# A change to a kernel

A Trainium2 kernel in raw Bass. Each change is traced through the code before it is run; then its result is given, and at the end why.

## The inputs

From the reference program:

~~~python
D_MODEL = 2048
BATCH = 1
SEQ = 256
DEPTH = 2
MIX = D_MODEL
HALF = MIX // 2
HEAD_DIM = 128
N_HEADS = HALF // HEAD_DIM
POOL_WINDOWS = (2, 4, 8, 16)
POOL_GROUPS = len(POOL_WINDOWS)
POOL_GW = HALF // POOL_GROUPS
MOBA_BLOCK = 256
MOBA_TOPK = 3
MOBA_Q_CHUNK = 64
DSA_TOPK_MAX = 256
DSA_IDX_HEADS = 8
DSA_IDX_DIM = 64
DSA_Q_CHUNK = 128
CONV_WIDTH = 31
N_EVEN = (DEPTH + 1) // 2
N_ODD = DEPTH // 2
EVEN_WIDTHS = (HALF, HALF, HALF, HALF, MIX)
EVEN_IN = 4 * HALF + MIX
ODD_WIDTHS = (HALF, HALF, HALF, DSA_IDX_HEADS * DSA_IDX_DIM, DSA_IDX_HEADS, DSA_IDX_DIM, HALF, HALF, MIX)
ODD_IN = 5 * HALF + DSA_IDX_HEADS * DSA_IDX_DIM + DSA_IDX_HEADS + DSA_IDX_DIM + MIX
EPS = 1e-6
NEG_INF = -1e30
kernel_name = 'hybrid_pool_moba_dsa_conformer_trunk'
_drawn_inputs = setup_inputs
def setup_inputs(seed: int = 0) -> dict:
    key = jax.random.key(seed)
    ks = jax.random.split(key, 18)
    f32 = jnp.float32
    def nrm(k, shape, s):
        return jax.random.normal(k, shape, f32) * s
    return {
        'x': nrm(ks[0], (BATCH, SEQ, D_MODEL), 1.0),
        'c': nrm(ks[1], (BATCH, D_MODEL), 1.0),
        'norm_g': 1.0 + nrm(ks[2], (DEPTH, D_MODEL), 0.02),
        'ada_w': nrm(ks[3], (DEPTH, D_MODEL, 3 * D_MODEL), 0.5 * D_MODEL ** -0.5),
        'ada_b': nrm(ks[4], (DEPTH, 3 * D_MODEL), 0.02),
        'w_out': nrm(ks[5], (DEPTH, MIX, D_MODEL), MIX ** -0.5),
        'ev_w_in': nrm(ks[6], (N_EVEN, D_MODEL, EVEN_IN), D_MODEL ** -0.5),
        'pool_w': nrm(ks[7], (N_EVEN, POOL_GROUPS, POOL_GW, POOL_GW), POOL_GW ** -0.5),
        'pool_scale': 1.0 + nrm(ks[8], (N_EVEN, HALF), 0.1),
        'moba_qn': 1.0 + nrm(ks[9], (N_EVEN, HEAD_DIM), 0.02),
        'moba_kn': 1.0 + nrm(ks[10], (N_EVEN, HEAD_DIM), 0.02),
        'od_w_in': nrm(ks[11], (N_ODD, D_MODEL, ODD_IN), D_MODEL ** -0.5),
        'dsa_qn': 1.0 + nrm(ks[12], (N_ODD, HEAD_DIM), 0.02),
        'dsa_kn': 1.0 + nrm(ks[13], (N_ODD, HEAD_DIM), 0.02),
        'conv_w': nrm(ks[14], (N_ODD, CONV_WIDTH, HALF), CONV_WIDTH ** -0.5),
        'conv_b': nrm(ks[15], (N_ODD, HALF), 0.02),
        'conv_ln_g': 1.0 + nrm(ks[16], (N_ODD, HALF), 0.02),
        'conv_ln_b': nrm(ks[17], (N_ODD, HALF), 0.02),
    }
def setup_inputs(seed=0):
    import zlib
    import numpy as np
    out = dict(_drawn_inputs(seed))
    spreads = {}
    factors = {'norm_g': 5.089,
     'ada_b': 2.986,
     'pool_scale': 3.602,
     'moba_qn': 8.0,
     'moba_kn': 8.0,
     'dsa_qn': 8.0,
     'dsa_kn': 8.0,
     'conv_b': 8.0,
     'conv_ln_g': 8.0,
     'conv_ln_b': 8.0}
    for name, (base, spread) in spreads.items():
        noise = np.random.default_rng([zlib.crc32(name.encode()), seed]).standard_normal(out[name].shape)
        drawn = base * np.exp(spread * noise) if base else spread * noise
        out[name] = __import__('jax').numpy.asarray(drawn.astype(out[name].dtype))
    for name, factor in factors.items():
        out[name] = (out[name] * factor).astype(out[name].dtype)
    return out
~~~

## The kernel

This version passes the check below. Parts that the changes do not touch are left out, as marked.

~~~python
from contextlib import ExitStack
import concourse.bass as bass
from concourse import mybir
F32 = mybir.dt.float32
F32R = mybir.dt.float32r
ALU = mybir.AluOpType
ACT = mybir.ActivationFunctionType
AX_X = mybir.AxisListType.X
P = 128
D_MODEL = 2048
SEQ = 256
HALF = D_MODEL // 2
KC = D_MODEL // P
HC = HALF // P
# ... lines 15 to 23 left out
KEYS = P + SEQ
U0, Q0, V0, G0, O0 = 0, 8, 24, 32, 48
AB1, QI1, KW1, Q1, V1, G1, O1 = 64, 80, 84, 85, 101, 109, 125
N_SLABS = 141
AHEAD = 2
K0, K1 = Q0 + 8, Q1 + 8
PIECE = 1024
UNITS = D_MODEL // P
GROUP = 4
FIRST = 4 * UNITS
PIECES = [("h", 0, 0), ("h", 0, 1), ("h", 0, 2), ("h", 0, 3), ("h", 1, 0), ("h", 1, 1), ("gate", 0, 0),
          ("gate", 0, 1), ("h", 1, 2), ("h", 1, 3), ("gate", 1, 0), ("gate", 1, 1)]
UNIT_RATES = ((10, 34, 2), (34, 45, 1), (45, 47, 2), (47, 48, 1), (48, 62, 2),
# ... lines 37 to 42 stand in the diff
C_NORM = C_C + KC
C_ADAB = C_NORM + 2 * KC
C_PSC = C_ADAB + len(PIECES) * HC
C_QK = C_PSC + HC
C_CW = C_QK + 4
C_CB = C_CW + HC * CONV_WIDTH
C_LG = C_CB + HC
C_LB = C_LG + HC
N_PAR = C_LB + HC
def shift_col(layer, j):
    return HC * H_PIECE[layer][j // GROUP] + 4 * (j % GROUP // 2) + 2 + j % 2
def units_at(w):
    first = 4 * UNITS
# ... lines 56 to 60 left out
def conv_plan():
    ops = [(2 * m + s, k) for m in range(HC // 2) for k in range(CONV_WIDTH) for s in range(2)]
    plan, n = {}, 0
    for w0, w1, taps in ((72, 86, 7), (86, 94, 8), (94, 98, 3), (98, 101, 8), (101, 102, 4), (102, 104, 7),
                         (104, 106, 4), (106, 110, 6)):
        for w in range(w0, w1):
            plan[w] = ops[n:n + taps]
            assert all(w > max(AB1 + 2 * j + 1, AB1 + WIDE[1] - 1) for j, _ in plan[w])
# ... lines 69 to 71 left out
def build(nc, xT, params, pool_w, w_slabs, ada_units, x1_dram, outT):
    ctx = ExitStack()
    with ctx:
        def sb(name, shape, dt=F32):
            return ctx.enter_context(nc.sbuf_tensor(name, shape, dt))
        def sem(name):
            return ctx.enter_context(nc.semaphore(name))
# ... lines 79 to 82 left out
        acc = sb("acc", [P, 2, PIECE])
        hhi = sb("hhi", [P, KC, SEQ], F32R)
        hlo = sb("hlo", [P, KC, SEQ], F32R)
        both_g = sb("both_g", [P, KC, 2, SEQ], F32R)
        ghi, glo = both_g[:, :, 0, :], both_g[:, :, 1, :]
# ... lines 88 to 105 left out
        cact = sb("cact", [P, KC])
        tab = sb("tab", [P, 1])
        ctmp = sb("ctmp", [P, KC])
        mod = sb("mod", [P, len(PIECES) * HC])
        hgain = sb("hgain", [P, KC])
        st = sb("st", [P, 5, 2 * KC])
        rr = sb("rr", [P, 2 * KC])
        nm = sb("nm", [P, 2, QT])
        ls = sb("ls", [P, 2, QT])
        rl = sb("rl", [P, 2, QT])
        m8 = sb("m8", [P, QT, 8])
        wi = sb("wi", [P, QT, IDX_HEADS])
        lnh = sb("lnh", [P, 2 * HC])
# ... lines 119 to 124 stand in the diff
        VX = V[:].rearrange("p a (b t) -> p (a b) t", t=SEQ)
        KT = X[:, HC:2 * HC, :].rearrange("p a t -> p (a t)").rearrange("p (q n) -> p q n", q=QT)
        PW = V[:].rearrange("p a (b c) -> p (a b) c", c=512).rearrange("p g (k n) -> p g k n", k=2)
        poolA, poolB = (t[:].rearrange("p a b -> p (a b)")[:, 0:2 * (SEQ + 16)].rearrange("p (c t) -> p c t", c=2)
                        for t in (SP, PTs))
        par_in, x_in, pw_in = sem("par_in"), sem("x_in"), sem("pw_in")
        raw_in = [sem(f"raw_in{i}") for i in range(4)]
        y_in = [sem(f"y_in{i}") for i in range(2)]
        ada_in = [sem(f"ada_in{i}") for i in range(8)]
        hi_done = sem("hi_done")
        lo_done = sem("lo_done")
        pe_half = sem("pe_half")
        z_free = [sem(f"z_free{i}") for i in range(2)]
        ada_done = sem("ada_done")
        acc_zero = sem("acc_zero")
# ... lines 140 to 145 stand in the diff
        dve_seq = sem("dve_seq")
        act_seq = sem("act_seq")
        sq_done = sem("sq_done")
        stat_done = sem("stat_done")
        var_ready = sem("var_ready")
        root_done = sem("root_done")
        diag_ready = sem("diag_ready")
        spread = sem("spread")
        rr_ready = sem("rr_ready")
        r_copied = sem("r_copied")
        q_read = sem("q_read")
        s_read = sem("s_read")
        xr_done = sem("xr_done")
# ... lines 159 to 173 left out
        pv_done, o_copied = sem("pv_done"), sem("o_copied")
# ... lines 175 to 183 left out
        def run(eng, w0, w1, step):
            with eng.Fori(0, (w1 - w0) // 2) as t:
                step(w0, t)
                step(w0 + 1, t)
            if (w1 - w0) % 2:
                step(w1 - 1, None)
# ... lines 190 to 208 left out
        def x_written(eng, layer, count):
            last = (O0, O1)[layer] + count - 1
# ... lines 211 to 220 left out
        def load_spare(eng):
            eng.wait_ge(ada_done, FIRST + 4)
# ... lines 223 to 225 left out
        def load_slab(eng, w, t):
            for half in range(2):
# ... lines 228 to 237 left out
                k0 = K0 if w < V0 else K1
                if k0 <= w < k0 + HC:
                    second = (w - k0) % 2
                    k = 8 * second + 4 * half
                    eng.dma_start(raw[:, slot].rearrange("p (a k) n -> p a (k n)", a=2),
                                  w_slabs[bass.ds(now(w - second, t), 2), :, k:k + 4, :]
                                  .rearrange("a p k n -> p a (k n)")).then_inc(raw_in[slot], 16)
                    continue
                eng.dma_start(raw[:, slot], w_slabs[bass.ds(now(w, t), 1), :, 8 * half:8 * half + 8, :]
                              .rearrange("a p k n -> p (a k) n")).then_inc(raw_in[slot], 16)
        @block.sync
        def _(sp):
            sp.sem_inc(lo_done, 4 + 2 * UNSPLIT)
            sp.sem_inc(ada_done, 4)
            sp.dma_start(par[:], params).then_inc(par_in, 16)
            def load_units(n, count, t):
                for u in range(count):
                    unit = n + u if t is None else n + u + 4 * t
                    if n >= FIRST:
                        sp.wait_ge(ada_done, unit + 1)
                    elif unit >= 8:
                        sp.wait_ge(ada_done, unit - 3)
                    sp.dma_start(unit_at(n + u), ada_units[bass.ds(unit, 1)].rearrange("a p n -> p (a n)"))\
# ... lines 261 to 263 left out
            def load_halves(p):
                for n in range(UNITS):
                    unit, half, u = UNITS * p + n, n // 8, n % 8
                    sp.wait_ge(ada_done, unit - 3)
                    sp.dma_start(unit_at(unit).rearrange("p (a n) -> p a n", a=2),
                                 ada_units[UNITS * p + 2 * u:UNITS * p + 2 * u + 2, :,
                                           PIECE // 2 * half:PIECE // 2 * (half + 1)]
                                 .rearrange("a p n -> p a n")).then_inc(ada_in[unit_slot(unit)], 16)
            load_units(6, 2 * UNITS - 6, None)
            load_halves(2)
            load_units(3 * UNITS, UNITS, None)
# ... lines 275 to 285 left out
            for w0, w1 in ((13, 14), (14, 22), (22, 34), (34, 48), (48, 62), (62, 72),
                           (72, 91), (91, 99), (99, 110), (110, 125), (125, 131),
                           (131, 132), (132, N_SLABS - AHEAD)):
# ... lines 289 to 291 left out
                else:
                    run(sp, w0, w1, step)
# ... lines 294 to 299 left out
        def _(pool):
            n = [0]
            def own(ins):
                n[0] += 1
                ins.then_inc(pool_self, 1)
                pool.wait_ge(pool_self, n[0])
            pool.memset(acc[:, 0, :], 0.0).then_inc(acc_zero, 1)
            pool.memset(acc[:, 1, :], 0.0).then_inc(acc_zero, 1)
            pool.memset(tab[:], 1.0).then_inc(const, 1)
            pool.memset(ones[:], 1.0).then_inc(const, 1)
            own(pool.memset(ident[:], 0.0))
            pool.affine_select(out=ident[:], in_=ident[:], compare_op=ALU.not_equal, fill=1.0, base=0,
                               pattern=[[-1, P]], channel_multiplier=1).then_inc(const, 1)
            pool.memset(U[:, :, 0:PAD], 0.0).then_inc(const, 1)
            pool.iota(rc[:], pattern=[[1, 16]], base=1, channel_multiplier=0,
                      allow_small_or_imprecise_dtypes=True).then_inc(const, 1)
            for c0, c1, q0 in ((0, P, 0), (P, KEYS, P)):
                own(pool.iota(D[:, c0:c1], pattern=[[1, c1 - c0]], base=-q0, channel_multiplier=-1,
# ... lines 318 to 325 stand in the diff
                for h in heads:
                    a = HC * layer + h
                    if a >= 2:
                        pool.wait_ge(s_added, a - 1)
                    pool.tensor_scalar(DS[:, a % 2, :], mask[:], 2.0 ** -(h + 1), None, ALU.mult)\
                        .then_inc(ds_ready, 1)
            def load_x(layer, m):
                src = xT if layer == 0 else x1_dram
                if m >= 2:
                    pool.wait_ge(pv_done, HC * (layer + 1))
                    out = VX[:, 4 * (m - 2):4 * (m - 1), :]
                elif layer == 0:
                    pool.wait_ge(d_ready, 4)
# ... lines 339 to 343 left out
            def add_square(j):
                pool.wait_ge(sq_done, KC + j + 1)
                if j == 0:
                    own(pool.tensor_copy(squares, T[:, 0, :]))
                else:
                    own(pool.tensor_tensor(squares, squares, T[:, j % 2, :], ALU.add))
                pool.sem_inc(stat_done, 1)
            def store_x(layer, m):
                x_written(pool, layer, 4 * (m + 1))
                pool.dma_start((x1_dram if layer == 0 else outT)[:, 4 * m:4 * m + 4, :],
                               X[:, 4 * m:4 * m + 4, :]).then_inc(store[m], 16)
            clear(2)
            clear(3)
# ... lines 357 to 366 stand in the diff
            load_x(0, 3)
            own(pool.memset(PTs[:, 0, :], 0.0))
            for c0, c1, q0 in ((0, P, 0), (P, KEYS, P)):
# ... lines 370 to 380 stand in the diff
                store_x(0, m)
            clear(10)
            store_x(0, 3)
            clear(11)
            pool.wait_ge(z_free[KW1 % 2], KW1 // 2 + 2)
            pool.dma_start(KI[IDX_DIM:2 * IDX_DIM, :], KW[0:IDX_DIM, :]).then_inc(ki_in, 16)
            pool.wait_ge(mask_ready, 1)
            slopes(1)
            for m in range(4):
                pool.wait_ge(store[m], 16)
            load_x(1, 2)
# ... lines 392 to 397 stand in the diff
                pool.wait_ge(store[m], 32)
        @block.scalar
        def _(act):
            act.sem_inc(pe_half, 4)
            act.sem_inc(hi_done, 2 * UNSPLIT)
            n = [0]
            def own(ins):
                n[0] += 1
                ins.then_inc(act_seq, 1)
                act.wait_ge(act_seq, n[0])
            def hi(w, t, halves=(0, 1)):
                for half in halves:
                    slot = half_slot(w, half)
# ... lines 411 to 427 left out
            def full_h(chunks):
                for j in chunks:
                    col = shift_col(0, j)
                    act.wait_ge(xr_done, j + 1)
                    act.activation(X[:, j, :], X[:, j, :], ACT.Identity, bias=mod[:, col:col + 1])\
                       .then_inc(h_done, 1)
                    act.wait_ge(h_done, j + 1)
                    act.activation(hhi[:, j, :], X[:, j, :], ACT.Copy).then_inc(hhi_done, 1)
            def upper_h(layer, chunks):
                for j in chunks:
                    col = shift_col(layer, j)
                    act.wait_ge(xr_done, KC * layer + j + 1)
                    act.activation(hhi[:, j, :], X[:, j, :], ACT.Identity, bias=mod[:, col:col + 1])\
# ... lines 441 to 444 left out
            def evict_qk(w, t, q0, kind, layer):
                product(w, t)
                gain = qgain[:, layer:layer + 1] if kind == "q" else 1.0
                act.activation(X[:, bass.ds(now(w, t) - q0, 1), :].rearrange("p a t -> p (a t)"),
# ... lines 449 to 478 left out
            def round_gated(w, t, g0, layer):
                c = now(w, t) - g0
                act.wait_ge(gated, KC * layer + c + 1)
                act.activation(ghi[:, bass.ds(c, 1), :].rearrange("p a t -> p (a t)"), SG[:, w % 2, :],
# ... lines 483 to 487 left out
            def attend(layer, i):
# ... lines 489 to 505 left out
                if 0 <= i - 2 < HC:
                    a = HC * layer + i - 2
                    act.wait_ge(pv_done, a + 1)
                    act.activation(X[:, i - 2, :], O[:, 0:SEQ], ACT.Copy).then_inc(o_copied, 1)
                if 0 <= i < HC:
                    a = HC * layer + i
                    act.wait_ge(max_done, a + 1)
                    for q, (c0, c1) in enumerate(((0, P), (P, KEYS))):
                        e = act.activation(SP[:, a % 2, c0:c1], SP[:, a % 2, c0:c1], ACT.Exp,
# ... lines 515 to 526 left out
            for l in range(2):
                own(act.activation(qgain[:, l:l + 1], par[:, C_QK + 2 * l:C_QK + 2 * l + 1], ACT.Copy,
# ... lines 529 to 542 left out
            for c0, c1, slabs in ((0, 2, (2,)), (2, 4, (3, 4)), (4, 8, (5, 6)), (8, 10, (7,)), (10, 12, (8, 9))):
                full_h(range(c0, c1))
# ... lines 545 to 569 left out
            for w in range(K0, V0):
# ... lines 571 to 574 left out
            for w in range(V0, G0 + 5):
                hi(w + AHEAD, None)
                if w < G0:
                    evict_v(w, V0, 0)
                else:
                    tanh_gate(w, None, G0, 0)
                if w == V0:
                    pool_evict(3)
                    root(1, 2 * KC)
                attend(0, w - V0 - 3)
# ... lines 585 to 587 left out
            run(act, 38, O0, lambda w, t: step_g(w, t, G0, 0))
            def square_new(j, t):
                w = O0 + j
                act.wait_ge(z_free[w % 2], bank_uses(w, t) + 2)
                act.wait_ge(stat_done, KC + now(j, t) - 1)
                act.activation(T[:, j % 2, :], flat(X[:, bass.ds(now(j, t), 1), :]), ACT.Square)\
                   .then_inc(sq_done, 1)
            def step_o0(w, t):
                hi(w + AHEAD, t, (0,))
                square_new(w - O0 - 1, t)
                hi(w + AHEAD, t, (1,))
            round_gated(O0 - 1, None, G0, 0)
            hi(O0 + AHEAD, None)
            step_o0(49, None)
            run(act, 50, AB1 - 2, step_o0)
            step_o0(AB1 - 2, None)
            hi(AB1 + 1, None, (0,))
# ... lines 605 to 608 left out
            hi(AB1 + 1, None, (1,))
# ... lines 610 to 618 left out
            def step_ab(w, t):
                hi(w + AHEAD, t)
                product(w, t)
                pair = (w - AB1) // 2
# ... lines 623 to 631 left out
            act.wait_ge(pe_half, 2 * (AB1 + WIDE[1]) + 4)
# ... lines 633 to 645 left out
            run(act, 74, QI1, step_ab)
            def step_qi(w, t):
                hi(w + AHEAD, t)
                product(w, t)
                act.activation(QI[:, bass.ds(now(w, t) - QI1, 1), :].rearrange("p a t -> p (a t)"),
                               Z[w % 2][:, 0:SEQ], ACT.Copy).then_inc(z_free[w % 2], 1)
            run(act, QI1, KW1, step_qi)
# ... lines 653 to 700 left out
            run(act, 119, O1, lambda w, t: step_g(w, t, G1, 1))
            round_gated(O1 - 1, None, G1, 1)
            hi(O1 + AHEAD, None)
            run(act, O1 + 1, N_SLABS - AHEAD, lambda w, t: hi(w + AHEAD, t))
        @block.tensor
        def _(pe):
# ... lines 707 to 712 left out
            def slab(w, t, ahi, alo, gated_last=None, between=None):
                out = Z[w % 2][:, 0:SEQ]
                pe.wait_ge(z_free[w % 2], bank_uses(w, t) + 1)
                for half in range(2):
                    s = half_slot(w, half)
                    pe.wait_ge(lo_done, 2 * now(w, t) + half + 1 + 4)
                    for k in range(8):
                        c = 8 * half + k
                        if gated_last is not None and c >= KC - 2:
                            pe.wait_ge(glo_done, gated_last - KC + c + 1)
                        mm(out, whi[:, s, k, :], ahi[:, c, :], start=(c == 0), stop=False)
                        mm(out, whi[:, s, k, :], alo[:, c, :], start=False, stop=False)
                        last = mm(out, wlo[:, s, k, :], ahi[:, c, :], start=False, stop=(c == KC - 1))
                        if between is not None and c < KC - 1:
                            between(c)
                    last.then_inc(pe_half, 1)
            def slab_both(w, t, gated_last=None, between=None):
                out = Z[w % 2]
                pe.wait_ge(z_free[w % 2], bank_uses(w, t) + 1)
                for half in range(2):
                    s = half_slot(w, half)
                    pe.wait_ge(lo_done, 2 * now(w, t) + half + 1 + 4)
                    for k in range(8):
                        c = 8 * half + k
                        if gated_last is not None and c >= KC - 2:
                            pe.wait_ge(glo_done, gated_last - KC + c + 1)
                        if c:
                            mm(out[:, 0:SEQ], wlo[:, s, k, :], ghi[:, c, :], start=False, stop=False,
                               skip_group_check=True)
                        last = mm(out[:], whi[:, s, k, :], flat(both_g[:, c]), start=(c == 0), stop=(c == KC - 1),
                                  skip_group_check=True)
                        if c == 0:
                            mm(out[:, 0:SEQ], wlo[:, s, k, :], ghi[:, c, :], start=False, stop=False,
                               skip_group_check=True)
                        if between is not None and c < KC - 1:
                            between(c)
                    last.then_inc(pe_half, 1)
            def wide_chunk(layer, w0, c):
                count = WIDE[layer]
                pe.wait_ge(hhi_done, KC * layer + c + 1)
                for s in range(count):
# ... lines 754 to 757 left out
                    mm(wide(s), whi[:, slot, k, :], hhi[:, c, :], start=(c == 0 and s % 2 == 0), stop=False,
                       skip_group_check=True)
                    mm(wide(s), wlo[:, slot, k, :], hhi[:, c, :], start=False, stop=False, skip_group_check=True)
                pe.wait_ge(hlo_done, KC * layer + c + 1)
                for s in range(count):
                    half, k = (count * c + s) // 8, (count * c + s) % 8
                    last = mm(wide(s), whi[:, half_slot(w0, half), k, :], hlo[:, c, :], start=False,
# ... lines 765 to 778 left out
            def slab_h(w, t):
                slab(w, t, hhi, hlo)
            def slab_g(w, t):
                slab(w, t, ghi, glo)
            def by_token(bank, chunk, first, last):
                for q in range(QT):
                    ins = mm(bank[:, q:q + 1], chunk[:, q * P:(q + 1) * P], ones[:, 0:1],
                             start=(first and q == 0), stop=last, skip_group_check=True)
                return ins
            def x_stat(i, runtime=None):
                pe.wait_ge(sq_done, (i if runtime is None else runtime) + 1)
                by_token(M, T[:, i % 2, :], i % KC == 0, i % KC == KC - 1).then_inc(stat_done, 1)
            def spread_token(i):
                pe.wait_ge(diag_ready, i + 1)
                for q in range(QT):
                    ins = mm(XB[:, q * P:(q + 1) * P], ones[:], KD[:, q, :], start=True, stop=True)
                ins.then_inc(spread, 1)
            def reduce_part(p, j, half=False):
                if j == 0 and not half:
# ... lines 798 to 805 stand in the diff
                return ins
# ... lines 807 to 814 stand in the diff
                    ins = mm(M[:, bass.ds(q * KC + now(w, t) - q0, 1)], T[:, w % 2, q * P:(q + 1) * P],
                             ones[:, 0:1], start=True, stop=True)
                ins.then_inc(qk_stat, 1)
            def pool_product(g):
                if g == 0:
                    pe.wait_ge(pw_in, 16)
                pe.wait_ge(d_ready, g + 1)
                if g:
                    pe.wait_ge(pool_out, 2 * g)
                for o in range(2):
                    for k in range(2):
                        ins = mm(PT[:, o * SEQ:(o + 1) * SEQ], PW[:, g, k, o * P:(o + 1) * P],
                                 Y[:, 2 * g + k, :], start=(k == 0), stop=(k == 1))
                ins.then_inc(pool_mm, 1)
            def slab_v(w, v0, keys=False):
# ... lines 830 to 834 left out
                for half in range(2):
                    s = half_slot(w, half)
                    pe.wait_ge(lo_done, 2 * w + half + 1 + 4)
                    for k in range(4):
# ... lines 839 to 843 left out
                        for q in range(QT):
# ... lines 845 to 847 left out
                            mm(out, hhi[:, c, tokens], upper, start=(c == 0 and q == 0), stop=False,
                               skip_group_check=True)
                            mm(out, hlo[:, c, tokens], upper, start=False, stop=False, skip_group_check=True)
                            last = mm(out, hhi[:, c, tokens], lower, start=False, stop=(c == KC - 1),
                                      skip_group_check=True)
                    last.then_inc(pe_half, 1)
            def attend(layer, v0, w):
# ... lines 855 to 874 left out
                        .then_inc(scored, 1)
                if 0 <= i - 1 < HC:
                    a = HC * layer + i - 1
                    pe.wait_ge(p_scaled, 2 * (a + 1))
                    if a:
                        pe.wait_ge(pt_copied, a)
                    else:
                        pe.wait_ge(pool_out, HC)
                    for keys in range(0, KEYS, P):
                        ins = nc.tensor.transpose(PT[:, keys:keys + P], SP[:, a % 2, keys:keys + P], ident[:])
                    ins.then_inc(pt_done, 1)
                if 0 <= i - 2 < HC:
                    a, h = HC * layer + i - 2, i - 2
# ... lines 888 to 894 stand in the diff
                    mm(O[:, P:SEQ], V[:, 1, h * P:(h + 1) * P], PTs[:, a % 2, SEQ:KEYS],
                       start=False, stop=True).then_inc(pv_done, 1)
            def logits(hh):
                c, p0 = hh // 2, IDX_DIM * (hh % 2)
                keys = KW if p0 == 0 else KI
                if hh == 0:
                    pe.wait_ge(z_free[KW1 % 2], KW1 // 2 + 2)
                    pe.wait_ge(s_read, 8)
                if hh == 1:
                    pe.wait_ge(ki_in, 16)
                if hh >= 2:
                    pe.wait_ge(relu, hh - 1)
                mm(S[hh % 2][:, 0:P], QI[p0:p0 + IDX_DIM, c, 0:P], keys[p0:p0 + IDX_DIM, 0:P],
# ... lines 908 to 914 left out
            def reduce_half(p, half):
                pe.wait_ge(ada_done, UNITS * p + 8 * (half + 1) + 4)
                if not half:
                    pe.wait_ge(mod_done, p)
                for j in range(4 * half, 4 * half + 4):
                    ins = reduce_part(p, j, half=True)
                if not half:
                    ins.then_inc(half_sum, 1)
            for c in range(12):
                p = c // GROUP
                if c % GROUP == 0 and p not in halved:
                    reduce_piece(p)
# ... lines 927 to 936 left out
            pe.wait_ge(ada_done, UNITS * 4 + 4)
            for j in range(4, HC):
                reduce_part(3, j)
# ... lines 940 to 942 left out
            def slab_stat(q0):
                def step(w, t):
                    slab_h(w, t)
                    qk_stats(w - 1, t, q0)
                return step
            slab_h(12, None)
            for i in range(4):
                pe.wait_ge(q_read, i + 1)
                for q in range(QT):
                    ins = mm(M[:, q * KC + i:q * KC + i + 1], (T, SG)[i // 2][:, i % 2, q * P:(q + 1) * P],
                             ones[:, 0:1], start=True, stop=True)
                ins.then_inc(qk_stat, 1)
            slab_h(13, None)
            qk_stats(12, None, Q0)
            slab_stat(Q0)(14, None)
            pool_product(0)
            slab_stat(Q0)(15, None)
            for w in range(K0, V0):
                slab_v(w, K0, keys=True)
                if w == K0:
# ... lines 963 to 973 stand in the diff
                    slab_h(w, None)
# ... lines 975 to 988 stand in the diff
            for j in range(4):
                reduce_part(8, j)
            x_stat(2 * KC - 1)
            for j in range(4, HC):
                reduce_part(8, j)
            keep_warm(4)
            spread_token(1)
            keep_warm(6)
            pe.wait_ge(s_added, HC)
            for c in range(KC):
                if c == 2 * GROUP:
                    reduce_piece(9)
                wide_chunk(1, AB1, c)
            run(pe, AB1 + WIDE[1], KW1, slab_h)
            slab_h(KW1, None)
            slab_h(85, None)
# ... lines 1005 to 1016 left out
            for w in range(V1, 117):
                if w < G1:
                    slab_v(w, V1)
                elif w == 113:
                    pe.wait_ge(ln_sq, 1)
                    slab(w, None, hhi, hlo, between=lambda c: c < HC and
                         by_token(XB, U[:, c, 0:SEQ], c == 0, c == HC - 1))
                    pe.sem_inc(var_mm, 1)
                else:
                    slab_h(w, None)
                attend(1, V1, w)
                if w == 110:
                    pe.wait_ge(conv_seq, N_TAPS)
                    for j in range(HC):
                        ins = mm(XB[:, 0:SEQ], ones[:], Y[:, j, :], start=(j == 0), stop=(j == HC - 1))
# ... lines 1032 to 1044 stand in the diff
            def seq(ins):
                n[0] += 1
                ins.then_inc(dve_seq, 1)
            def settle():
                dve.wait_ge(dve_seq, n[0])
            def lo(w, t, halves=(0, 1)):
                for half in halves:
                    s = half_slot(w, half)
                    dve.wait_ge(hi_done, 2 * now(w, t) + half + 1)
                    source = spare_half(half) if w == UNSPLIT else raw[:, s]
                    dve.tensor_tensor(wlo[:, s], source, whi[:, s].bitcast(F32), ALU.subtract)\
                        .then_inc(lo_done, 1)
            def add_units(first, count, t):
                for u in range(count):
                    unit = first + u if t is None else first + u + 4 * t
                    p = first // UNITS
                    k = unit - UNITS * p
                    dve.wait_ge(ada_in[unit_slot(first + u)], 16 * unit_uses(first + u, t))
                    dve.wait_ge(ada_done, unit + 4)
                    dve.scalar_tensor_tensor(acc[:, p % 2, :], unit_at(first + u), cact[:, bass.ds(k, 1)],
                                             acc[:, p % 2, :], ALU.mult, ALU.add).then_inc(ada_done, 1)
            def units(w, t):
                first, count = units_at(w)
                if count:
                    if t is None and first % UNITS == 0:
                        dve.wait_ge(acc_zero, first // UNITS + 1)
                    add_units(first, count, t)
            def half_units(first, count):
                for unit in range(first, first + count):
                    u, p, half = unit % UNITS, unit // UNITS, PIECE // 2
                    out = acc[:, p % 2, PIECE // 2 * (u // 8):PIECE // 2 * (u // 8 + 1)]
                    k = 2 * (u % 8)
                    dve.wait_ge(ada_in[unit_slot(unit)], 16 * unit_uses(unit, None))
                    dve.wait_ge(ada_done, unit + 4)
                    seq(dve.scalar_tensor_tensor(out, unit_at(unit)[:, 0:half], cact[:, k:k + 1], out,
                                                 ALU.mult, ALU.add))
                    settle()
# ... lines 1082 to 1091 stand in the diff
                col = C_NORM + KC * layer + j
                scales = mod[:, p * HC + 4 * h0:p * HC + 4 * h1].rearrange("p (h c) -> p h c", c=4)[:, :, 0:2]
                out, gain = (a.rearrange("p (h c) -> p h c", c=2) for a in (
                    hgain[:, j:j + 2 * (h1 - h0)], par[:, col:col + 2 * (h1 - h0)]))
                return dve.scalar_tensor_tensor(out, scales, 1.0, gain, ALU.add, ALU.mult)
            def make_gain(layer, g, h0=0):
                dve.wait_ge(mod_done, H_PIECE[layer][g] + 1)
                gain_cols(layer, g, h0, 2).then_inc(gain_ready, 1)
            def rsqrt(i, cols, src, count, keys=None):
                a, s, r, y = (st[:, k, 0:cols] for k in (0, 1, 2, 3))
                if keys is not None:
                    parts = a.rearrange("p (q n) -> p q n", q=QT)
                    seq(dve.tensor_scalar(parts[:, :, HC:KC], keys, 1.0 / count, EPS, ALU.mult, ALU.add))
                    a, src = parts[:, :, 0:HC], src.rearrange("p (q n) -> p q n", q=QT)[:, :, 0:HC]
                    settle()
                dve.tensor_scalar(a, src, 1.0 / count, EPS, ALU.mult, ALU.add).then_inc(var_ready, 1)
# ... lines 1108 to 1115 left out
                seq(dve.scalar_tensor_tensor(rr[:, 0:cols], st[:, 4, 0:cols], 1.5, r, ALU.add, ALU.mult))
# ... lines 1117 to 1129 left out
            def lower_h(layer, j):
# ... lines 1131 to 1133 left out
                if layer == 0:
                    dve.tensor_tensor(hlo[:, j, :], X[:, j, :], hhi[:, j, :].bitcast(F32), ALU.subtract)\
                       .then_inc(hlo_done, 1)
                    return
                dve.scalar_tensor_tensor(hlo[:, j, :], X[:, j, :], mod[:, col:col + 1],
                                         hhi[:, j, :].bitcast(F32), ALU.add, ALU.subtract).then_inc(hlo_done, 1)
# ... lines 1140 to 1145 left out
            def gate(w, t, g0, layer):
# ... lines 1147 to 1151 left out
                dve.scalar_tensor_tensor(SG[:, w % 2, :], T[:, w % 2, :], 1.0, Z[w % 2][:, 0:SEQ],
                                         ALU.add, ALU.mult).then_inc(z_free[w % 2], 1)
                if src is X and t is None:
                    dve.wait_ge(o_copied, i + 1 - HC * (1 + layer) if layer == 0 else HC + (w - g0) + 1)
                dve.wait_ge(z_free[w % 2], bank_uses(w, t) + 2)
                dve.scalar_tensor_tensor(SG[:, w % 2, :], flat(src[:, bass.ds(j, 1), :]), factor,
                                         SG[:, w % 2, :], ALU.mult, ALU.mult).then_inc(gated, 1)
            def split_gated(w, t, g0, layer):
                c = now(w, t) - g0
                dve.wait_ge(ghi_done, KC * layer + c + 1)
                dve.tensor_tensor(flat(glo[:, bass.ds(c, 1), :]), SG[:, w % 2, :],
                                  flat(ghi[:, bass.ds(c, 1), :]).bitcast(F32), ALU.subtract)\
                    .then_inc(glo_done, 1)
            def add_x(w, t, o0, layer):
# ... lines 1166 to 1170 left out
                x = VX[:, bass.ds(seg, 1), :] if second else U[:, bass.ds(seg, 1), PAD:PAD + SEQ]
                out, factor = flat(X[:, bass.ds(j, 1), :]), mod[:, bass.ds(gcol + j, 1)]
                if layer == 1:
                    seq(dve.scalar_tensor_tensor(out, Z[w % 2][:, 0:SEQ], factor, flat(x), ALU.mult, ALU.add))
                    settle()
                    dve.scalar_tensor_tensor(out, Z[w % 2][:, SEQ:2 * SEQ], factor, out,
                                             ALU.mult, ALU.add).then_inc(z_free[w % 2], 1)
                    return
                dve.scalar_tensor_tensor(out, Z[w % 2][:, 0:SEQ], factor, flat(x),
                                         ALU.mult, ALU.add).then_inc(z_free[w % 2], 1)
            def pool_branch(g):
# ... lines 1182 to 1184 left out
                for lev in range(g + 1):
                    dst = bufs[lev % 2]
                    seq(dve.tensor_tensor(dst[:, :, s:SEQ + 16] if lev == 0 else dst[:, :, 2 * s - 1:SEQ + 16],
                                          src[:, :, s:SEQ + 16] if lev == 0 else src[:, :, 2 * s - 1:SEQ + 16],
                                          src[:, :, 0:SEQ + 16 - s] if lev == 0 else
                                          src[:, :, s - 1:SEQ + 16 - s], ALU.add))
# ... lines 1191 to 1198 left out
                for c in range(2):
                    ins = dve.tensor_tensor(d[:, c, 0:win], src[:, c, 16:16 + win], u[:, c, 16:16 + win],
# ... lines 1201 to 1205 left out
            def attend(layer, i):
# ... lines 1207 to 1213 left out
                if 0 <= i < HC:
# ... lines 1215 to 1219 left out
                    for q, (c0, c1) in enumerate(((0, P), (P, KEYS))):
                        ins = dve.scalar_tensor_tensor(SP[:, a % 2, c0:c1], S[a % 2][:, c0:c1],
                                                       rr[:, KC * q + i:KC * q + i + 1], DS[:, a % 2, c0:c1],
                                                       ALU.mult, ALU.add)
# ... lines 1224 to 1227 left out
                if 0 <= i < HC:
                    settle()
                    dve.wait_ge(s_added, a0(layer, i) + 1)
                    for q, (c0, c1) in enumerate(((0, P), (P, KEYS))):
                        ins = dve.tensor_reduce(nm[:, i % 2, q:q + 1], SP[:, i % 2, c0:c1], AX_X, ALU.max,
# ... lines 1233 to 1239 left out
            def divide(layer, i):
                if 0 <= i < HC:
# ... lines 1242 to 1245 left out
                    for q, (c0, c1) in enumerate(((0, P), (P, KEYS))):
                        ins = dve.tensor_scalar(SP[:, i % 2, c0:c1], SP[:, i % 2, c0:c1], rl[:, i % 2, q:q + 1],
# ... lines 1248 to 1251 left out
            def conv(w):
                for j, k in plan.get(w, ()):
                    wcol = C_CW + j * CONV_WIDTH + k
                    if k == 0:
                        dve.wait_ge(u_done, max(4, j + 1))
                        ins = dve.tensor_scalar(Y[:, j, :], U[:, j, 0:SEQ], par[:, wcol:wcol + 1],
                                                par[:, C_CB + j:C_CB + j + 1], ALU.mult, ALU.add)
                    else:
                        dve.wait_ge(conv_seq, taps[0] - 1)
                        ins = dve.scalar_tensor_tensor(Y[:, j, :], U[:, j, k:k + SEQ], par[:, wcol:wcol + 1],
                                                       Y[:, j, :], ALU.mult, ALU.add)
# ... lines 1263 to 1265 left out
            seq(dve.tensor_scalar(ctmp[:], ctmp[:], 1.0, None, ALU.add))
# ... lines 1267 to 1273 left out
            def first_half(p):
                dve.wait_ge(half_sum, (2, 3).index(p) + 1)
# ... lines 1276 to 1297 left out
            add_units(UNITS, 1, None)
            dve.wait_ge(r_copied, 1)
            whole(0)
            add_units(UNITS + 1, 15, None)
            dve.wait_ge(acc_zero, 3)
            half_units(2 * UNITS, 1)
            whole(1)
            half_units(2 * UNITS + 1, 7)
            half_units(2 * UNITS + 8, 1)
            first_half(2)
            half_units(2 * UNITS + 9, 7)
# ... lines 1309 to 1334 left out
            run(dve, 14, 16, plain)
# ... lines 1336 to 1341 left out
            run(dve, 18, 20, plain)
            run(dve, 20, 22, plain)
            keep_piece(4)
            run(dve, 22, V0, plain)
# ... lines 1346 to 1362 left out
            for w in range(V0, G0 + 5):
                if w == V0 + 5:
                    keep_piece(5)
                attention_step(w, V0, G0, 0)
# ... lines 1367 to 1372 left out
            for w in range(37, O0):
# ... lines 1374 to 1376 left out
            def step_o(o0, layer):
                def step(w, t):
                    last = w + AHEAD >= N_SLABS
# ... lines 1380 to 1386 left out
            split_gated(O0 - 1, None, G0, 0)
            dve.wait_ge(mod_done, GATE[0] + 1)
            dve.wait_ge(xr_in[0], 16)
            step_o(O0, 0)(48, None)
            step_o(O0, 0)(49, None)
            step_o(O0, 0)(50, None)
            step_o(O0, 0)(51, None)
            keep_piece(7)
            dve.wait_ge(xr_in[1], 16)
            run(dve, 52, 56, step_o(O0, 0))
            dve.wait_ge(mod_done, GATE[0] + 2)
            dve.wait_ge(xr_in[2], 16)
            step_o(O0, 0)(56, None)
            step_o(O0, 0)(57, None)
            step_o(O0, 0)(58, None)
            step_o(O0, 0)(59, None)
            dve.wait_ge(xr_in[3], 16)
            run(dve, 60, 62, step_o(O0, 0))
            step_o(O0, 0)(62, None)
# ... lines 1406 to 1408 left out
            add_x(63, None, O0, 0)
# ... lines 1410 to 1435 left out
            def conv_silu(w):
                for j in range(2 * (w - 116), 2 * (w - 115)):
                    dve.wait_ge(ln_act, j + 1)
                    dve.scalar_tensor_tensor(Y[:, j, :], U[:, j, 0:SEQ], 1.0, Y[:, j, :],
                                             ALU.add, ALU.mult).then_inc(ln_out, 1)
# ... lines 1441 to 1443 left out
            for pair in range(4):
                half_a, tanh_b = (T, SG)[pair % 2][:, 0, :], (T, SG)[pair % 2][:, 1, :]
                if pair < 2:
                    dve.wait_ge(z_free[pair], (AB1 + WIDE[1]) // 2 + 1)
                else:
                    dve.wait_ge(s_read, 4 + 2 * (pair - 1))
                dve.scalar_tensor_tensor(U[:, pair, PAD:PAD + SEQ], tanh_b, 1.0, half_a,
                                         ALU.add, ALU.mult).then_inc(u_done, 1)
# ... lines 1452 to 1457 left out
            for w in range(AB1 + WIDE[1], 117):
                if w == 111:
                    dve.wait_ge(mean_mm, 1)
                    for j in range(HC):
                        seq(dve.scalar_tensor_tensor(Y[:, j, :], XB[:, 0:SEQ], -1.0 / HALF, Y[:, j, :],
                                                     ALU.mult, ALU.add))
# ... lines 1464 to 1476 left out
                if w < QI1 and w % 2:
                    j = (w - AB1) // 2
                    dve.wait_ge(z_free[1], w // 2 + 2)
                    dve.wait_ge(z_free[0], w // 2 + 2)
                    dve.scalar_tensor_tensor(U[:, j, PAD:PAD + SEQ], T[:, 1, :], 1.0, T[:, 0, :],
                                             ALU.add, ALU.mult).then_inc(u_done, 1)
# ... lines 1483 to 1489 left out
                if 86 <= w < 94:
# ... lines 1491 to 1496 left out
                    for q, (c0, c1) in enumerate(((0, P), (P, KEYS))):
                        dve.scalar_tensor_tensor(PTs[:, 0, c0:c1], SP[:, hh % 2, c0:c1], wi[:, q, hh:hh + 1],
                                                 PTs[:, 0, c0:c1], ALU.mult, ALU.add).then_inc(score, 1)
                if 94 <= w < 98:
                    if w == 94:
                        dve.wait_ge(score, 2 * IDX_HEADS)
                    for r in range(2):
                        for q, (c0, c1) in enumerate(((0, P), (P, KEYS))):
                            seq(dve.max(m8[:, q, :], PTs[:, r, c0:c1]))
                        settle()
                        for q, (c0, c1) in enumerate(((0, P), (P, KEYS))):
                            seq(dve.match_replace(PTs[:, 1 - r, c0:c1], m8[:, q, :], PTs[:, r, c0:c1], -3e38))
                        settle()
                if w == 98:
                    seq(dve.tensor_scalar(MK[:], PTs[:, 0, :], -2e38, -BIG, ALU.is_ge, ALU.mult))
                    settle()
                    dve.tensor_tensor(MK[:], MK[:], D[:], ALU.add).then_inc(mask_ready, 1)
# ... lines 1514 to 1520 left out
            for half in range(2):
# ... lines 1522 to 1528 left out
                dve.wait_ge(mod_done, GATE[1] + half + 1)
# ... lines 1530 to 1538 left out
def kernel(**inputs):
# ... lines 1540 to 1564 left out
    w_slabs = np.concatenate([wide(w_slabs[:WIDE[0]]), w_slabs[WIDE[0]:V0], by_token(w_slabs[V0:G0]), w_slabs[G0:AB1],
                              wide(w_slabs[AB1:AB1 + WIDE[1]]), w_slabs[AB1 + WIDE[1]:V1], by_token(w_slabs[V1:G1]),
                              w_slabs[G1:]])
    def piece(a, kind, layer, n):
# ... lines 1569 to 1574 left out
    def two_rows(units):
        return units.reshape(UNITS // 2, 2, P, 2, PIECE // 2).transpose(3, 0, 2, 1, 4).reshape(UNITS, P, PIECE)
    pieces = [piece(inputs["ada_w"], *which).reshape(UNITS, P, PIECE) for which in PIECES]
    pieces[3] = two_rows(pieces[3])
    ada_units = np.concatenate(pieces)
    params = np.concatenate(
        [cols(inputs["c"]), cols(inputs["norm_g"])] + [cols(piece(inputs["ada_b"], *which)) for which in PIECES]
# ... lines 1582 to 1601 left out
~~~

## The check

Each version is built for the chip and then run in the instruction-level simulator with its race detector on. The run must end, and the outputs must be finite and agree with the reference within bounds. A version can fail by a data race, a semaphore race, a deadlock, NaN or inf, wrong values, a read of memory that it has not written, or a refusal by the build. The simulator fills memory that was never written with NaN and refuses most reads of bytes that still belong to an earlier tile.

## Change 1, to the kernel above

~~~diff
--- before.py
+++ after.py
@@ -37,6 +37,7 @@
               (62, 70, 1), (70, 72, 2), (110, 111, 2), (112, 113, 2), (115, 117, 1), (121, 125, 1), (125, 132, 2))
 H_PIECE = {0: (0, 1, 2, 3), 1: (4, 5, 8, 9)}
 GATE = {0: 6, 1: 10}
+ON_PE, ON_POOL = (0, 1, 2, 3, 8, 9), (4, 5, 6, 7, 10, 11)
 WIDE = (12, 8)
 UNSPLIT = WIDE[0]
 C_C = 0
@@ -119,6 +120,7 @@
         qgain = sb("qgain", [P, 2])
         ksum = sb("ksum", [P, QT, HC])
         rc = sb("rc", [P, 16])
+        sums = sb("sums", [P, len(ON_POOL), HC])
         psum = [ctx.enter_context(nc.psum_tensor(f"bank{i}", [P, 512], F32)) for i in range(8)]
         Z, S, PT, O, M, XB = psum[0:2], psum[2:4], psum[4], psum[5], psum[6], psum[7]
         squares = SP[:, 0, 0:SEQ]
@@ -140,6 +142,7 @@
         mod_sum = sem("mod_sum")
         half_sum = sem("half_sum")
         mod_done = sem("mod_done")
+        row_in = sem("row_in")
         cexp = sem("cexp")
         const = sem("const")
         pool_self = sem("pool_self")
@@ -318,8 +321,19 @@
                               allow_small_or_imprecise_dtypes=True))
                 own(pool.affine_select(out=D[:, c0:c1], in_=D[:, c0:c1], compare_op=ALU.is_ge, fill=-BIG,
                                        base=q0, pattern=[[-1, c1 - c0]], channel_multiplier=1))
+            def sum_piece(p):
+                i = ON_POOL.index(p)
+                pool.wait_ge(ada_done, UNITS * (p + 1) + 4)
+                own(pool.partition_all_reduce(acc[:, p % 2, :], acc[:, p % 2, :], P, bass.bass_isa.ReduceOp.add))
+                with nc.allow_non_contiguous_dma(reason="a row of sums onto the partitions"):
+                    pool.dma_start(sums[:, i, :], acc[0, p % 2, :].rearrange("(j p) -> p j", p=P))\
+                        .then_inc(row_in, 16)
             def clear(piece):
-                pool.wait_ge(mod_sum, piece - 1)
+                p = piece - 2
+                if p in ON_PE:
+                    pool.wait_ge(mod_sum, ON_PE.index(p) + 1)
+                else:
+                    pool.wait_ge(row_in, 16 * (ON_POOL.index(p) + 1))
                 pool.memset(acc[:, piece % 2, :], 0.0).then_inc(acc_zero, 1)
             def slopes(layer, heads=range(HC)):
                 mask = D if layer == 0 else MK
@@ -357,10 +371,12 @@
             clear(4)
             clear(5)
             pool.dma_start(PW, pool_w).then_inc(pw_in, 16)
+            sum_piece(4)
             clear(6)
             load_x(0, 0)
             load_x(0, 1)
             slopes(0, range(0, 2))
+            sum_piece(5)
             clear(7)
             slopes(0, range(2, HC))
             load_x(0, 2)
@@ -370,11 +386,13 @@
                 pool.affine_select(out=PTs[:, 0, c0:c1], in_=PTs[:, 0, c0:c1], compare_op=ALU.is_ge,
                                    fill=NEG_INF, base=q0, pattern=[[-1, c1 - c0]],
                                    channel_multiplier=1).then_inc(cm_ready, 1)
+            sum_piece(6)
             clear(8)
+            sum_piece(7)
+            clear(9)
             pool.wait_ge(pt_done, HC)
             add_square(0)
             add_square(1)
-            clear(9)
             for m in range(3):
                 for j in range(4 * m + 2, 4 * m + 6):
                     add_square(j)
@@ -392,6 +410,8 @@
             load_x(1, 3)
             load_x(1, 0)
             load_x(1, 1)
+            sum_piece(10)
+            sum_piece(11)
             for m in range(3):
                 store_x(1, m)
             for m in range(3):
@@ -798,8 +818,8 @@
                     pe.wait_ge(ada_done, UNITS * (p + 1) + 4)
                     if p >= 1:
                         pe.wait_ge(mod_done, p)
-                    if p >= 6:
-                        pe.wait_ge(o_copied, HC if p < 10 else 2 * HC)
+                    if p >= 8:
+                        pe.wait_ge(o_copied, HC)
                 ins = mm(O[:, j:j + 1], acc[:, p % 2, j * P:(j + 1) * P], ones[:, 0:1], start=True, stop=True)
                 if j == HC - 1:
                     ins.then_inc(mod_sum, 1)
@@ -807,8 +827,6 @@
             def reduce_piece(p):
                 for j in range(HC):
                     reduce_part(p, j)
-            def with_piece(p):
-                return lambda c: c < HC and reduce_part(p, c)
             def qk_stats(w, t, q0):
                 pe.wait_ge(z_free[w % 2], bank_uses(w, t) + 2)
                 for q in range(QT):
@@ -888,7 +906,7 @@
                     pe.wait_ge(pt_copied, a + 1)
                     b = (v0 + h // 2) % 2
                     pe.wait_ge(z_free[b], (v0 + 1 - b) // 2 + 1 + 2 * (h // 4 + 1))
-                    pe.wait_ge(mod_done, 6 if layer == 0 else 10)
+                    pe.wait_ge(mod_done, 4 if layer == 0 else 10)
                     if a:
                         pe.wait_ge(o_copied, a)
                     mm(O[:, 0:SEQ], V[:, 0, h * P:(h + 1) * P], PTs[:, a % 2, 0:SEQ], start=True, stop=False)
@@ -963,11 +981,7 @@
                     qk_stats(w - 1, None, Q0)
                 if w < K0 + 2:
                     pool_product(w - K0 + 1)
-                if w == 20:
-                    reduce_piece(4)
             for w in range(V0, G0 + 5):
-                if w == V0 + 4:
-                    reduce_piece(5)
                 if w < G0:
                     slab_v(w, V0)
                 else:
@@ -975,14 +989,10 @@
                 if w == V0:
                     pool_product(3)
                 attend(0, V0, w)
-            run(pe, 37, 42, slab_h)
-            slab(42, None, hhi, hlo, between=with_piece(6))
-            run(pe, 43, O0, slab_h)
+            run(pe, 37, O0, slab_h)
             pe.wait_ge(glo_done, KC - 2)
             slab(48, None, ghi, glo, KC)
-            slab_g(49, None)
-            slab(50, None, ghi, glo, between=with_piece(7))
-            run(pe, 51, AB1, slab_g)
+            run(pe, 49, AB1, slab_g)
             pe.wait_ge(stat_done, 2 * KC - 2)
             by_token(M, squares, True, False)
             x_stat(2 * KC - 2)
@@ -1032,13 +1042,10 @@
                     ins.then_inc(mean_mm, 1)
                 if w == 114:
                     spread_token(2)
-            run(pe, 117, 124, slab_h)
-            slab(124, None, hhi, hlo, between=with_piece(10))
+            run(pe, 117, 125, slab_h)
             pe.wait_ge(glo_done, 2 * KC - 2)
             slab_both(125, None, 2 * KC)
-            run(pe, 126, 133, slab_both)
-            slab_both(133, None, between=with_piece(11))
-            run(pe, 134, N_SLABS, slab_both)
+            run(pe, 126, N_SLABS, slab_both)
         @block.vector
         def _(dve):
             n = [0]
@@ -1082,10 +1089,14 @@
                     dve.scalar_tensor_tensor(out, unit_at(unit)[:, half:], cact[:, k + 1:k + 2], out,
                                              ALU.mult, ALU.add).then_inc(ada_done, 1)
             def keep_cols(p, c0, c1):
-                return dve.tensor_tensor(mod[:, p * HC + c0:p * HC + c1], O[:, c0:c1],
+                source = O if p in ON_PE else sums[:, ON_POOL.index(p), :]
+                return dve.tensor_tensor(mod[:, p * HC + c0:p * HC + c1], source[:, c0:c1],
                                          par[:, C_ADAB + p * HC + c0:C_ADAB + p * HC + c1], ALU.add)
             def keep_piece(p, first=0):
-                dve.wait_ge(mod_sum, p + 1)
+                if p in ON_PE:
+                    dve.wait_ge(mod_sum, ON_PE.index(p) + 1)
+                else:
+                    dve.wait_ge(row_in, 16 * (ON_POOL.index(p) + 1))
                 keep_cols(p, first, HC).then_inc(mod_done, 1)
             def gain_cols(layer, g, h0, h1):
                 p, j = H_PIECE[layer][g], GROUP * g + 2 * h0
~~~

### Trace

1. The hunks, in order.
 - Constants: `ON_PE` holds pieces 0-3, 8, 9 and `ON_POOL` holds 4-7, 10, 11.
 - SBUF `sums` [128, 6, 8] fp32 is added, 192 B a partition, with semaphore `row_in`.
 - Pool: `sum_piece` (all-reduce in place in `acc`, then a DMA to `sums`); `clear` waits on `mod_sum` or `row_in`.
 - Pool order: sums of 4, 5, 6, 7, 10 and 11 are inserted; `clear(9)` moves ahead of the squares.
 - PE: the `o_copied` condition changes, `with_piece` goes, the attention wait on `mod_done` falls from 6 to 4, six reductions go and the runs are merged.
 - DVE: `keep_cols` and `keep_piece` choose between bank O and `sums`.

2. Renumbered `mod_sum`. PE now increments it for pieces 0, 1, 2, 3, 8, 9, giving 1 to 6. `clear(2)` waits for 1, `clear(5)` for 4, `clear(10)` (p=8) for index 4 + 1 = 5, and `clear(11)` (p=9) for 6. `keep_piece` uses the same formula. The counts agree.

3. Unit totals. `UNIT_RATES` starts at unit 64 with w=10. Piece 4 ends at w=17, piece 5 at 25, piece 6 at 33. Piece 7 takes 11 units over w=34-44, 4 over 45-46 and 1 at 47. Piece 8 takes 48-55 and piece 9 takes 56-65. Piece 10 takes four at 66-69, four at 70-71, two each at 110 and 112, one each at 115, 116, 121 and 122: sixteen. Piece 11 takes 123, 124 and 125-131: 2 + 14 = 16. `ada_done` starts at 4, so `UNITS * (p + 1) + 4` means every unit of p has landed: 84 after w=17, 100 after w=25, 132 after w=47, 196 after w=131.

4. Can `acc` be touched by two engines at once? `sum_piece(4)` waits for 84, reduces `acc[:, 0, :]` in place under `own`, so the DMA issues only after `pool_self` shows completion. `clear(6)` waits `row_in` 16 before its memset, and DVE at w=26 waits `acc_zero` 7 since unit 96 is a multiple of 16 in an unrolled step. Piece 7 at w=34 waits for 8, which follows `row_in` 32. Piece 8 at w=48 waits for 9, which follows `row_in` 48; piece 9 at w=56 waits for 10, after 64. No overlap remains.

5. Cross-core hazard on Pool: the all-reduce writes partitions that other cores own, and a memset follows. The Trainium skill's GPSIMD page says that consecutive Pool instructions are not a barrier, but that a wait on the producer's semaphore is. `own` supplies that wait, and the memset additionally follows the DMA's count.

6. Does `row_in` mix two DMAs? The skill's DMA page warns that two transfers in flight on one semaphore can meet a lower threshold with partial counts. For 4-7 each DMA is awaited by a `clear` before the next is issued (16, 32, 48, 64). Between `sum_piece(10)` and `sum_piece(11)` there is no Pool wait on `row_in`. However, `sum_piece(11)` waits `ada_done` 196, reached only by DVE's units at w=131. DVE's `mod_done, GATE[1] + half + 1` needs 11 for half 0, and `mod_done` is incremented by DVE's own `keep_piece`, so the wait on `row_in` 80 for piece 10 must lie ahead of it, and the units of slabs 125-131 come with the output steps that follow. The lines with `keep_piece(10)` are left out, but this order makes DMA 11 issue after the wait for 80 has passed.

7. Deadlock through Pool order, early part. DVE's `keep_piece(4)` after w=21 needs 84, already met. `keep_piece(5)` before w=29 needs Pool past `load_x(0, 0)`, whose printed wait is `d_ready` 4, and heads 0 and 1 of `slopes`, which wait on nothing. PE's `pool_product(3)` at V0 consumes `d_ready` 4, so that branch is due by then. The remaining slopes follow `sum_piece(5)` and serve head 2 onward, first scored around w=29. No cycle shows.

8. Middle part. `load_x(0, 2)` waits `pv_done` 8, met around w=36, then `sum_piece(6)` goes at once. `sum_piece(7)` needs DVE's w=47, and neither DVE nor PE needs a square from Pool before O0=48. `keep_piece(7)` after w=51 needs only that sum. The squares now start after 132 and the transfer; ACT's `stat_done` wait is met later, not never.

9. Late part. `load_x(1, 2)` and `load_x(1, 3)` wait `pv_done` 16, reached within the attention loop that ends at 116. Piece 10 finishes at w=122. `sum_piece(11)` holds back `store_x(1, 0)`, but DVE's output steps do not need the stores. `keep_piece(11)` is needed for half 1, from w=133, after unit 191 at w=131.

10. Bank O. Attention in layer 0 waits `mod_done` 4: pieces 0-3 are the only early ones read out of O, and 4-7 now read `sums`. Piece 8 waits `mod_done` 8 and `o_copied` 8. Piece 9 waits 9 and comes before layer 1's attention, which waits `mod_done` 10. The dropped `2 * HC` guard applied to 10 and 11 only, which no longer write O.

11. Merged runs. `run(pe, 37, O0)` has 11 slabs: five pairs and 47. `run(pe, 49, AB1)` has 15, `run(pe, 117, 125)` 8, `run(pe, 126, N_SLABS)` 15. Banks go by `w % 2` and counts through `now`, so the parity holds. The waits that left with the reductions guarded O and `acc`, covered above. The printed uses of `with_piece` are all removed.

12. Layout. PE gave column j as the sum over partitions of `acc[:, j*P + p]` on partition p. The DMA's `"(j p) -> p j"` puts element j*128+p into `sums[p, i, j]`: the same. Each of the six `sums` rows is written once, before its reader.

13. Operands. `acc[0, p % 2, :]` reads 1024 elements of partition 0, spread as 128 by 8 four-byte runs, inside the tensor's row. The skill's partition rule concerns later dims that step partitions; here none does on the source, and the destination steps partitions in dim 0. The non-contiguous last dim is declared allowed. The all-reduce works on SBUF fp32, legal for Pool; the Trainium skill does not say whether it may run in place, nor how an integer index forms the leading dim.

14. Weighing. No certain fault was found. The riskiest new access is DVE's read of `sums` for piece 10 while piece 11's DMA shares `row_in`, closed by `pool.wait_ge(ada_done, UNITS * (p + 1) + 4)`, which makes the second DMA wait for DVE's later units. The residual risk is a builder refusal of the new Pool operation or its row DMA. The forecast is a pass.

Verdict before the run: it passes the check (chance of passing: 72 in 100).

### Result

The version was refused by the build.

~~~text
AssertionError: Cannot rearrange SBTensorHandle or PSumTensorHandle across different partitions
  line 1609, in kernel: build(nc, *args)
  line 302, in build: @block.gpsimd
  line 374, in _: sum_piece(4)
  line 329, in sum_piece: pool.dma_start(sums[:, i, :], acc[0, p % 2, :].rearrange("(j p) -> p j", p=P))\
~~~

## Trying a fix

The build stops at the first `sum_piece(4)`, on `acc[0, p % 2, :].rearrange("(j p) -> p j", p=P)`, a line the change added. The integer 0 names one partition, and the rearrange would make 1024 elements of its row into a leading dimension of 128. An SBUF operand takes its partitions from its leading dimension only, so the builder refuses; the preceding all-reduce call got through. Writing `acc[0:1, ...]` would leave a 1 by 128 by 8 source against a 128 by 8 destination. The repair must deliver element j*128+p on partition p. The all-reduce leaves every sum on every partition, so Pool can keep that element of each group of 128, zero the others and fold each group into `sums`. Then `row_in` counts single increments, and both its waits must drop the factor 16.

~~~diff
--- before.py
+++ after.py
@@ -326,7 +326,12 @@
                 pool.wait_ge(ada_done, UNITS * (p + 1) + 4)
                 own(pool.partition_all_reduce(acc[:, p % 2, :], acc[:, p % 2, :], P, bass.bass_isa.ReduceOp.add))
-                with nc.allow_non_contiguous_dma(reason="a row of sums onto the partitions"):
-                    pool.dma_start(sums[:, i, :], acc[0, p % 2, :].rearrange("(j p) -> p j", p=P))\
-                        .then_inc(row_in, 16)
+                rows = acc[:, p % 2, :].rearrange("q (j n) -> q j n", n=P)
+                for sign in (1, -1):
+                    own(pool.affine_select(out=rows, in_=rows, compare_op=ALU.is_ge, fill=0.0, base=0,
+                                           pattern=[[0, HC], [sign, P]], channel_multiplier=-sign))
+                for h in (64, 32, 16, 8, 4, 2):
+                    own(pool.tensor_tensor(rows[:, :, 0:h], rows[:, :, 0:h], rows[:, :, h:2 * h], ALU.add))
+                own(pool.tensor_tensor(sums[:, i, :], rows[:, :, 0], rows[:, :, 1], ALU.add))
+                pool.sem_inc(row_in, 1)
             def clear(piece):
                 p = piece - 2
@@ -334,5 +339,5 @@
                     pool.wait_ge(mod_sum, ON_PE.index(p) + 1)
                 else:
-                    pool.wait_ge(row_in, 16 * (ON_POOL.index(p) + 1))
+                    pool.wait_ge(row_in, ON_POOL.index(p) + 1)
                 pool.memset(acc[:, piece % 2, :], 0.0).then_inc(acc_zero, 1)
             def slopes(layer, heads=range(HC)):
@@ -1097,5 +1102,5 @@
                     dve.wait_ge(mod_sum, ON_PE.index(p) + 1)
                 else:
-                    dve.wait_ge(row_in, 16 * (ON_POOL.index(p) + 1))
+                    dve.wait_ge(row_in, ON_POOL.index(p) + 1)
                 keep_cols(p, first, HC).then_inc(mod_done, 1)
             def gain_cols(layer, g, h0, h1):
~~~

No partition dimension is rearranged now. The two selects leave only n = partition in each group of 128; seven adds of zeros then bring that value into `sums` unchanged. `own` orders every step, and `row_in` rises after the last write, so its six counts run in order. The new risk is the two-dimensional select pattern with a step of 0. The in-place all-reduce has still not run in the simulator, and the later Pool order may hide a wait cycle. A pass is more likely than not. Chance of passing: 66 in 100.

The patched version passed the check.

The run bears out the cause and shows that the check accepts both selects, the step of 0 in their pattern and the in-place all-reduce; the patched version was not run on a chip. The patch cures the fault for the check, since no free-axis element becomes a partition. It gives up the row DMA: Pool runs two selects and seven adds per piece instead, each awaited by `own`.

## Why change 1 failed

The rule that decides the case is the builder's: a rearrange of a raw Bass SBUF or PSUM tensor (the message's `SBTensorHandle` or `PSumTensorHandle`) may not move elements between the partition axis and the free axis. The Trainium skill's DMA page gives a likely ground for it: the partition of an SBUF-side pattern is taken from dim 0, and later steps run inside that partition's row.

Before the change PE protected these sums. Its matmul took 128 columns of `acc` as the stationary operand, so each sum came out on its own partition of bank O, and no view had to cross partitions.

On a chip. The build refuses this version, so no program exists and nothing reaches a chip.

The trace in hindsight. Step 13 went wrong. It said "The skill's partition rule concerns later dims that step partitions; here none does on the source". It asked whether the bytes lie inside the row, left open "how an integer index forms the leading dim", and did not work out that dim 0 of the rearranged view would be made of free-axis elements. The printed kernel offers a contrast: its SBUF rearranges, such as `X[:, HC:2 * HC, :].rearrange("p a t -> p (a t)")`, keep the partition axis first and whole. Step 14 named a refusal of the row DMA as a residual risk, yet the verdict stayed a pass.

Step 12 verified the column arithmetic of a view that cannot be built. Step 6's hazard of a shared DMA semaphore did not decide this result, and the patched version has no such DMA. Step 13's doubt about the in-place all-reduce is answered for the check: the patched version keeps that line and passes.

To carry over. When a change to a raw Bass kernel moves a row of one SBUF partition onto many partitions, check that each rearranged SBUF view keeps the partition axis as dim 0, and check a PSUM view in the same way; a rearrange of an `SBTensorHandle` or `PSumTensorHandle` that turns free-axis elements into dim 0 is refused by this builder even if every byte is in bounds.
